# A change to a kernel

A Trainium2 kernel in Tile. Each change is traced through the code before it is run; then its result is given, and at the end why.

## The inputs

From the reference program:

~~~python
D_MODEL = 1024
BATCH = 1
SEQ = 256
DEPTH = 2
HEAD_DIM = 64
GDN_WIDTH = 3 * D_MODEL // 8
CONV_WIDTH = D_MODEL // 4
FOX_WIDTH = D_MODEL - GDN_WIDTH - CONV_WIDTH
MIX_WIDTH = GDN_WIDTH + CONV_WIDTH + FOX_WIDTH
GDN_HEADS = GDN_WIDTH // HEAD_DIM
FOX_HEADS = FOX_WIDTH // HEAD_DIM
GDN_SHORT_CONV = 4
GDN_CHUNK = 64
CONV_KERNEL = 31
FOX_BLOCK = 128
FFN_DENSE = ((8 * D_MODEL // 3 + 127) // 128) * 128
N_EXPERTS = 8
TOP_K = 2
FFN_EXPERT = 7 * D_MODEL // 2
MOE_BLOCK = 128
N_DENSE = (DEPTH + 1) // 2
N_MOE = DEPTH // 2
DEEPNORM_ALPHA = (2 * DEPTH) ** 0.25
DEEPNORM_BETA = (8 * DEPTH) ** -0.25
LN_EPS = 1e-5
NORM_EPS = 1e-6
IN_SIZES = (GDN_WIDTH, GDN_WIDTH, GDN_WIDTH, GDN_HEADS, GDN_HEADS, GDN_WIDTH,
            2 * CONV_WIDTH,
            FOX_WIDTH, FOX_WIDTH, FOX_WIDTH, FOX_HEADS)
IN_COLS = sum(IN_SIZES)
kernel_name = 'hybrid_gdn_conformer_fox_moe_deepnorm'
~~~

The reference program's inputs, by name, type and shape:

~~~text
x: float32 [1, 256, 1024]
w_in: float32 [2, 1024, 3218]
mix_scale: float32 [2, 1024]
w_out: float32 [2, 1024, 1024]
gdn_conv_w: float32 [2, 4, 1152]
gdn_a_log: float32 [2, 6]
gdn_dt_bias: float32 [2, 6]
gdn_norm_w: float32 [2, 64]
cnv_dw_w: float32 [2, 31, 256]
cnv_dw_b: float32 [2, 256]
cnv_ln_g: float32 [2, 256]
cnv_ln_b: float32 [2, 256]
fox_f_bias: float32 [2, 6]
ln_mix_g: float32 [2, 1024]
ln_mix_b: float32 [2, 1024]
ln_ffn_g: float32 [2, 1024]
ln_ffn_b: float32 [2, 1024]
ffn_w1: float32 [1, 1024, 2816]
ffn_w3: float32 [1, 1024, 2816]
ffn_w2: float32 [1, 2816, 1024]
moe_router: float32 [1, 1024, 8]
moe_w1: float32 [1, 8, 1024, 3584]
moe_w3: float32 [1, 8, 1024, 3584]
moe_w2: float32 [1, 8, 3584, 1024]
~~~

## The kernel

This version passes the check below. Parts that the changes do not touch are left out, as marked.

~~~python
from contextlib import ExitStack, nullcontext
import concourse.bass as bass
import concourse.tile as tile
from concourse import mybir
from concourse._compat import with_exitstack
F32 = mybir.dt.float32
F32R = mybir.dt.float32r
I32 = mybir.dt.int32
AF = mybir.ActivationFunctionType
OP = mybir.AluOpType
AX = mybir.AxisListType
PSUM = bass.MemoryType.PSUM
D = 1024
SEQ = 256
NB = 2
HD = 64
H = 6
# ... lines 18 to 23 stand in the diff
ORDER = 'TQVGFKkRCab'
TURNS = [None] + [0] * 21
FFN_DENSE = 2816
FFN_EXPERT = 3584
NE = 8
ALPHA = 4.0 ** 0.25
LN_EPS = 1e-5
NORM_EPS = 1e-6
BIG = 1.0e30
C_Q, C_K, C_V, C_DEC, C_GATE, C_GLU = 0, 384, 768, 1152, 1164, 1548
C_FQ, C_FK, C_FV = 2060, 2444, 2828
R_C4, R_C31, R_CB, R_LG, R_LB, R_MS, R_NW, R_ROWS = 0, 36, 98, 100, 102, 104, 112, 113
@with_exitstack
def tile_hybrid_decoder(ctx: ExitStack, tc: tile.TileContext, x_in, w_in, mix_scale, w_out, gdn_conv_w,
                        gdn_a_log, gdn_dt_bias, gdn_norm_w, cnv_dw_w, cnv_dw_b, cnv_ln_g, cnv_ln_b,
                        fox_f_bias, ln_mix_g, ln_mix_b, ln_ffn_g, ln_ffn_b, ffn_w1, ffn_w3, ffn_w2,
                        moe_router, moe_w1, moe_w3, moe_w2, out, stop=None):
    nc = tc.nc
    V, S, G, T = nc.vector, nc.scalar, nc.gpsimd, nc.tensor
    cst = ctx.enter_context(tc.tile_pool(name="cst", bufs=1))
    wp = {"more": None, "n": 0,
          "base": ctx.enter_context(tc.tile_pool(name="wgt", bufs=1, side="right", reuse_waits="tile"))}
    WB = (3, 2, 2)
    def more_weights(name):
        stack = ctx.enter_context(ExitStack())
        wp["more"] = stack.enter_context(tc.tile_pool(name=name, bufs=1, side="right", reuse_waits="tile"))
        wp["stack"] = stack
    def fewer_weights():
        wp["stack"].close()
        wp["more"] = None
    iot = cst.tile([128, 128], F32, name="iot")
    G.iota(iot, pattern=[[1, 128]], base=0, channel_multiplier=-1, allow_small_or_imprecise_dtypes=True)
    ident = cst.tile([128, 128], F32, name="ident")
    V.tensor_scalar(ident, iot, 0.0, None, op0=OP.is_equal)
    upper = cst.tile([128, 128], F32, name="upper")
    V.tensor_scalar(upper, iot, 0.0, None, op0=OP.is_ge)
    supper = cst.tile([128, 128], F32, name="supper")
    V.tensor_scalar(supper, iot, 0.0, None, op0=OP.is_gt)
    ones = cst.tile([128, 128], F32, name="ones")
    V.memset(ones, 1.0)
    bd = cst.tile([128, 128], F32, name="bd")
    V.memset(bd, 0.0)
    V.memset(bd[:64, :64], 1.0)
    V.memset(bd[64:, 64:], 1.0)
    ubd = cst.tile([128, 128], F32, name="ubd")
    V.tensor_mul(ubd, upper, bd)
    tmp_stack = ctx.enter_context(ExitStack())
    tmp = tmp_stack.enter_context(tc.tile_pool(name="tmp", bufs=1, side="right"))
    jp = tmp.tile([128, 64], F32, name="jp")
    up64 = cst.tile([128, 64], F32, name="up64")
    id64 = cst.tile([128, 64], F32, name="id64")
    msk_dt = cst.tile([128, 64], F32, name="msk_dt")
    for p in range(2):
        V.tensor_copy(jp[64 * p:64 * p + 64], iot[64 * p:64 * p + 64, 64 * p:64 * p + 64])
    V.tensor_scalar(up64, jp, 0.0, None, op0=OP.is_ge)
    V.tensor_scalar(id64, jp, 0.0, None, op0=OP.is_equal)
    V.tensor_scalar(msk_dt, up64, 2.0 * BIG, -BIG, op0=OP.mult, op1=OP.add)
    ci = tmp.tile([128, 64], I32, name="ci")
    ri = tmp.tile([128, 64], I32, name="ri")
    G.iota(ci, pattern=[[1, 64]], base=0, channel_multiplier=0)
    G.iota(ri, pattern=[[0, 64]], base=0, channel_multiplier=1)
    V.tensor_scalar(ri, ri, 63, None, op0=OP.bitwise_and)
    V.tensor_tensor(ri, ri, ci, op=OP.bitwise_xor)
    xr = tmp.tile([128, 64], F32, name="xr")
    V.tensor_copy(xr, ri)
    xlo_ = tmp.tile([128, 64], F32, name="xlo_")
    V.tensor_scalar(xlo_, jp, 0.0, None, op0=OP.is_lt)
    V.tensor_mul(xlo_, xlo_, xr)
    lvl = []
    for k in range(6):
        m = cst.tile([128, 64], F32, name=f"lvl{k}")
        V.tensor_scalar(m, xlo_, float(2 ** (k + 1)), None, op0=OP.is_lt)
        V.scalar_tensor_tensor(m, xlo_, float(2 ** k), m, op0=OP.is_ge, op1=OP.mult)
        lvl.append(m)
    lvl0t = cst.tile([128, 64], F32, name="lvl0t")
    V.tensor_scalar(lvl0t, jp, 0.0, None, op0=OP.is_gt)
    V.tensor_mul(lvl0t, lvl0t, xr)
    V.tensor_scalar(lvl0t, lvl0t, 1.0, None, op0=OP.is_equal)
    tmp_stack.close()
    fmask = cst.tile([128, 384], F32, name="fmask")
    V.tensor_scalar(fmask[:, 0:128], iot, 0.0, BIG, op0=OP.is_gt, op1=OP.mult)
    V.memset(fmask[:, 128:256], 0.0)
    V.tensor_copy(fmask[:, 256:384], fmask[:, 0:128])
    mhalf = cst.tile([128, 16], F32, name="mhalf")
    V.memset(mhalf, -0.5)
    xt = cst.tile([128, NB, D], F32, name="xt")
    for b in range(NB):
        nc.sync.dma_start(xt[:, b, :], x_in[0, b * 128:(b + 1) * 128, :])
    par, small = [], []
    for l in range(2):
        pt = cst.tile([128, 128], F32, name=f"par{l}")
        sm = cst.tile([128, 18], F32, name=f"small{l}")
        par.append(pt)
        small.append(sm)
    rt = cst.tile([128, 8, NE], F32, name="rt")
    def load_params(l, q):
        rows = cst.tile([R_ROWS, 128], F32, name="rows", tag="rows", bufs=1)
        q.dma_start(rows[R_C4:R_C31], gdn_conv_w[l].rearrange("k (i c) -> (k i) c", c=128))
        for i, t in enumerate((gdn_a_log, gdn_dt_bias, fox_f_bias)):
            q.dma_start(small[l][:, 6 * i:6 * i + 6],
                        bass.AP(tensor=t.tensor, offset=t.offset + l * H, ap=[[0, 128], [1, H]]))
        q.dma_start(rows[R_C31:R_CB], cnv_dw_w[l].rearrange("k (i c) -> (k i) c", c=128))
        q.dma_start(rows[R_CB:R_LG], cnv_dw_b[l].rearrange("(i c) -> i c", c=128))
        q.dma_start(rows[R_LG:R_LB], cnv_ln_g[l].rearrange("(i c) -> i c", c=128))
        q.dma_start(rows[R_LB:R_MS], cnv_ln_b[l].rearrange("(i c) -> i c", c=128))
        q.dma_start(rows[R_MS:R_NW], mix_scale[l].rearrange("(i c) -> i c", c=128))
        for s in range(2):
            q.dma_start(rows[R_NW:R_ROWS, 64 * s:64 * s + 64], gdn_norm_w[l].rearrange("(o c) -> o c", o=1))
        return rows
    def turn_params(l, rows, p):
        T.transpose(p[:, :R_ROWS], rows, ident[:R_ROWS, :R_ROWS])
        V.tensor_copy(par[l][:, :R_ROWS], p[:, :R_ROWS])
        V.tensor_scalar(par[l][:, R_MS:R_MS + 3], par[l][:, R_MS:R_MS + 3], par[l][:, R_NW:R_NW + 1], None,
                        op0=OP.mult)
        V.tensor_scalar(par[l][:, R_C31:R_CB], par[l][:, R_C31:R_CB], 0.5, None, op0=OP.mult)
        S.activation(small[l][:, 0:6], small[l][:, 0:6], AF.Exp)
        V.tensor_scalar(small[l][:, 0:6], small[l][:, 0:6], -1.0, None, op0=OP.mult)
    def bcast_row(dst, src_row):
        nc.gpsimd.dma_start(dst, bass.AP(tensor=src_row.tensor, offset=src_row.offset, ap=[[0, 128], [1, D]]))
    rows_ = [load_params(0, nc.scalar), None]
# ... lines 144 to 160 stand in the diff
            T.matmul(o, a[0], b[0], start=first and i == 0, stop=False)
            if wide:
                T.matmul(o, a[1], b[0], start=False, stop=False)
            else:
                T.matmul(o, a[0], b[1], start=False, stop=False)
        for i, (a, b) in enumerate(terms):
            if wide:
                T.matmul(o, a[0], b[1], start=False, stop=last and i == n - 1)
            else:
                T.matmul(o, a[1], b[0], start=False, stop=last and i == n - 1)
    def rsqrt_small(dst, src, n, eps, scale, pool):
        V.tensor_scalar(dst, src, scale, eps, op0=OP.mult, op1=OP.add)
        G.tensor_tensor(dst, dst, mhalf[:, :n], op=OP.pow)
    xhl = [cst.tile([128, 8, SEQ], F32R, name=n) for n in ("xth", "xtl")]
    def transpose_x(b, mk):
        for g in range(2):
            p = mk()
            for j in range(4):
                k = 4 * g + j
                T.transpose(p[:, j * 128:(j + 1) * 128], xt[:, b, k * 128:(k + 1) * 128], ident)
            pv = p.rearrange("p (j t) -> p j t", j=4)
            hi = xhl[0][:, 4 * g:4 * g + 4, b * 128:(b + 1) * 128]
            lo = xhl[1][:, 4 * g:4 * g + 4, b * 128:(b + 1) * 128]
            S.activation(hi, pv, AF.Copy)
            V.tensor_sub(lo, pv, hi.bitcast(F32))
    def layer_norm_block(b, y, gam, bet, lp):
        xb = xt[:, b, :]
        r = lp.tile([128, D], F32, name="lnr", tag="lnr", bufs=2) if y else xb
        for h, yy in enumerate(y or ()):
            V.scalar_tensor_tensor(r[:, 512 * h:512 * h + 512], xb[:, 512 * h:512 * h + 512], ALPHA, yy,
                                   op0=OP.mult, op1=OP.add)
        st = lp.tile([128, 2, 6], F32, name="lnst", tag="lnst", bufs=2)
        for h in range(2):
            V.bn_stats(st[:, h, :], r[:, 512 * h:512 * h + 512])
        mv = lp.tile([128, 2], F32, name="lnmv", tag="lnmv", bufs=2)
        V.bn_aggr(mv, st)
        rs = lp.tile([128, 1], F32, name="lnrs", tag="lnrs", bufs=2)
        rsqrt_small(rs, mv[:, 1:2], 1, LN_EPS, 1.0, lp)
        V.scalar_tensor_tensor(r, r, mv[:, 0:1], gam, op0=OP.subtract, op1=OP.mult)
        V.scalar_tensor_tensor(xb, r, rs, bet, op0=OP.mult, op1=OP.add)
    def store_x(src):
        for b in range(NB):
            nc.sync.dma_start(out[0, b * 128:(b + 1) * 128, :], src[:, b, :])
    def mixer(l):
        W = w_in[l].rearrange("(j p) c -> p j c", p=128)
        P = par[l]
        if wp["more"]:
            fewer_weights()
        with ExitStack() as es:
            mp = es.enter_context(tc.tile_pool(name=f"mixed{l}", bufs=1, reuse_waits="tile"))
            ps = es.enter_context(tc.tile_pool(name=f"mps{l}", bufs=1, space=PSUM, reuse_waits="tile"))
            inner = es.enter_context(ExitStack())
            gp = inner.enter_context(tc.tile_pool(name=f"mix{l}", bufs=1, reuse_waits="tile"))
# ... lines 214 to 223 left out
            mix = [mp.tile([128, 8, SEQ], F32R, name=n, tag=n) for n in ("mxh", "mxl")]
            def put_mixed(i, t, src, f):
                hi, lo = mix[0][:, i, t], mix[1][:, i, t]
                S.activation(hi, src, AF.Copy, scale=f)
                V.scalar_tensor_tensor(lo, src, f, hi.bitcast(F32), op0=OP.mult, op1=OP.subtract)
            turns = []
            def in_turn():
                k = turns.pop(0) if turns else None
                return nullcontext() if k is None else tc.issue_after(chain[min(k, len(chain) - 1)])
            def proj_tiles(c0, n, use):
                i = 0
                while i < n:
                    k = min(2, n - i)
                    w = load(W[:, :, c0 + 128 * i:c0 + 128 * (i + k)], 8, 128 * k)
                    for a in range(k):
                        p = pj()
                        with in_turn():
                            mm3(p[:, :SEQ], [((w[0][:, j, a * 128:a * 128 + 128], w[1][:, j, a * 128:a * 128 + 128]),
                                              (xhl[0][:, j, :], xhl[1][:, j, :])) for j in range(8)],
                                True, True, False)
                        use(i + a, p[:, :SEQ])
                    i += k
            def proj_tok(c0, n, use):
                w = load(W[:, :, c0:c0 + n], 8, n)
                for b in range(NB):
                    p = pj()
                    t = slice(b * 128, b * 128 + 128)
                    with in_turn():
                        mm3(p[:, :n], [((xhl[0][:, j, t], xhl[1][:, j, t]), (w[0][:, j, :], w[1][:, j, :]))
# ... lines 253 to 255 left out
            gs = gp.tile([128, NB, GW], F32, name="gs")
            def use_dz(b, p):
                V.tensor_copy(dz[:, b, :], p[:, 0:12])
                S.activation(gs[:, b, 0:244], p[:, 12:256], AF.Silu)
            proj_tok(C_DEC, 256, use_dz)
            sm = small[l]
            def softplus(dst, z, n):
                e = gp.tile([128, NB, 6], F32, name="spe", tag="spe", bufs=2)
                V.scalar_tensor_tensor(e, z, -1.0, z, op0=OP.mult, op1=OP.min)
                S.activation(e, e, AF.Exp)
                S.activation(e, e, AF.Ln, bias=1.0)
                V.scalar_tensor_tensor(dst, z, 0.0, e, op0=OP.max, op1=OP.add)
            gg = gp.tile([128, NB, H], F32, name="gg")
            V.tensor_add(dz[:, :, 0:6], dz[:, :, 0:6], sm[:, None, 6:12].to_broadcast([128, NB, H]))
            softplus(gg, dz[:, :, 0:6], 6)
            V.tensor_mul(gg, gg, sm[:, None, 0:6].to_broadcast([128, NB, H]))
            bet = gp.tile([128, NB, H], F32, name="bet")
            S.activation(bet, dz[:, :, 6:12], AF.Exp, scale=-1.0)
# ... lines 274 to 277 left out
            for b in range(NB):
                T.matmul(pg[:, 12 * b:12 * b + 6], ubd, gg[:, b, :], start=True, stop=True)
                T.matmul(pg[:, 12 * b + 6:12 * b + 12], bd, gg[:, b, :], start=True, stop=True)
            V.tensor_copy(gcs.rearrange("p b k h -> p (b k h)"), pg[:, :24])
            egc = gp.tile([128, NB, H], F32, name="egc")
            S.activation(egc, gcs[:, :, 0, :], AF.Exp)
            egd = gp.tile([128, NB, H], F32, name="egd")
            V.tensor_sub(egd, gcs[:, :, 1, :], gcs[:, :, 0, :])
            S.activation(egd, egd, AF.Exp)
            egl = gp.tile([128, 4, 3], F32, name="egl")
            pg = g1()
            for b in range(NB):
                for p in range(2):
                    for hp in range(2):
                        T.matmul(pg[64 * hp:64 * hp + 64, 3 * (2 * b + p):3 * (2 * b + p) + 3],
                                 bd[:, 64 * p:64 * p + 64], gg[:, b, hp::2], start=True, stop=True)
            S.activation(egl.rearrange("p c i -> p (c i)"), pg[:, :12], AF.Exp)
            DT = []
            for b in range(NB):
                r = gp.tile([128, H, 64], F32, name="drow", tag="sc", bufs=4)
                G.tensor_mul(r, up64[:, None, :].to_broadcast([128, H, 64]),
                             gg[:, b, :, None].to_broadcast([128, H, 64]))
                p = g1()
                T.matmul(p[:, :384], bd, r.rearrange("p h c -> p (h c)"), start=True, stop=True)
                d = gp.tile([128, H, 64], F32, name="dt", tag="dt", bufs=2)
                V.tensor_sub(d, p[:, :384].rearrange("p (h c) -> p h c", h=H),
                             gcs[:, b, 0, :, None].to_broadcast([128, H, 64]))
                V.tensor_tensor(d, d, msk_dt[:, None, :].to_broadcast([128, H, 64]), op=OP.min)
                S.activation(d, d, AF.Exp)
                DT.append(d)
            def short_conv(g, keep):
                def use(i, p):
                    ch = 3 * g + i
                    cv = gp.tile([128, SEQ], F32, name="cv", tag="cv", bufs=6)
                    c = R_C4 + 27 + ch
                    S.activation(cv, p, AF.Copy, scale=P[:, c:c + 1])
# ... lines 314 to 357 left out
            for b in range(NB):
# ... lines 359 to 362 left out
                kn = scaled(kt[b], rk[b], "kn", "sc", 4)
# ... lines 364 to 372 left out
            def in_chunk(b, left, name):
                p = g1(), g1()
                for h in range(H):
                    hp, i = h % 2, h // 2
                    hs = slice(64 * hp, 64 * hp + 64)
# ... lines 378 to 497 left out
            def fox_heads(tiles):
                for i in tiles:
# ... lines 500 to 505 left out
                    for hp in range(2):
                        h = 2 * i + hp
                        hs = slice(64 * hp, 64 * hp + 64)
# ... lines 509 to 526 left out
                        pt = f1()
# ... lines 528 to 541 left out
            def recurrence():
# ... lines 543 to 562 left out
                for b in range(NB):
# ... lines 564 to 566 left out
                    for c in range(2):
# ... lines 568 to 571 left out
                        else:
                            pve, pvo = g1(), g1()
                            for h in range(H):
                                hp, i = h % 2, h // 2
                                hs = slice(64 * hp, 64 * hp + 64)
# ... lines 577 to 582 left out
                            for h in range(H):
                                hp, i = h % 2, h // 2
                                hs = slice(64 * hp, 64 * hp + 64)
# ... lines 586 to 590 left out
                        if n < 3:
# ... lines 592 to 600 left out
                            else:
                                V.tensor_mul(sn, ST, egl[:, n, :, None].to_broadcast([128, 3, 64]))
# ... lines 603 to 611 left out
                    OA.append(o)
            steps = dict(R=recurrence, Q=queries, V=values, G=glu, C=long_conv, F=fox_values, K=lambda: fox_qk(0, 2),
# ... lines 614 to 617 left out
            for b in range(NB):
                sq = gp.tile([128, H, HD], F32, name="osq", tag="sc", bufs=4)
                S.activation(sq, OA[b], AF.Square)
# ... lines 621 to 624 left out
                V.tensor_mul(og, OA[b], gs[:, b, :].rearrange("p (h d) -> p h d", h=H))
# ... lines 626 to 628 left out
                for i in range(3):
                    T.transpose(p[:, 128 * i:128 * i + 128], ov[:, 128 * i:128 * i + 128], ident)
                    put_mixed(i, slice(128 * b, 128 * b + 128), p[:, 128 * i:128 * i + 128],
                              P[:, R_MS + i:R_MS + 1 + i])
            for b in range(NB):
                p = f1()
                for i in range(2):
                    T.transpose(p[:, 128 * i:128 * i + 128], ca[:, i, b * 128:b * 128 + 128], ident)
                st = gp.tile([128, 6], F32, name="cst", tag="cst", bufs=2)
# ... lines 638 to 645 left out
                for i in range(2):
                    T.transpose(p[:, 128 * i:128 * i + 128], cn[:, 128 * i:128 * i + 128], ident)
                m = gp.tile([128, 2, 128], F32, name="mb", tag="mb", bufs=2)
                for i in range(2):
                    S.activation(m[:, i, :], p[:, 128 * i:128 * i + 128], AF.Silu,
                                 bias=P[:, R_LB + i:R_LB + i + 1], scale=P[:, R_LG + i:R_LG + i + 1])
                    put_mixed(3 + i, slice(128 * b, 128 * b + 128), m[:, i, :], P[:, R_MS + 3 + i:R_MS + 4 + i])
            inner.close()
            more_weights(f"more{l}")
            gp = es.enter_context(tc.tile_pool(name=f"ln{l}", bufs=1, reuse_waits="tile"))
            gam = gp.tile([128, D], F32, name="gam")
            bta = gp.tile([128, D], F32, name="bta")
            bcast_row(gam, ln_mix_g[l])
            bcast_row(bta, ln_mix_b[l])
            WO = w_out[l].rearrange("(k p) d -> p k d", p=128)
            py = [[pj(), pj()], [g1(), g1()]]
            wo = [load(WO[:, 2 * k:2 * k + 2, :], 2, D, ("base", "more")[k // 2]) for k in range(4)]
            for b in range(NB):
                t = slice(b * 128, b * 128 + 128)
                for k, (hi, lo) in enumerate(wo):
                    for hf in range(2):
                        cc = slice(512 * hf, 512 * hf + 512)
                        mm3(py[b][hf], [((mix[0][:, 2 * k + q, t], mix[1][:, 2 * k + q, t]),
                                         (hi[:, q, cc], lo[:, q, cc])) for q in range(2)], k == 0, k == 3, True)
                layer_norm_block(b, py[b], gam, bta, gp)
# ... lines 671 to 674 left out
    xh, xl = [t.rearrange("p a b -> p (a b)").rearrange("p (b d) -> p b d", b=NB) for t in xhl]
    logits = cst.tile([128, NB, NE], F32, name="logits")
    def route(b, mk, lp):
        xT = lp.tile([128, 8, 128], F32, name="xT", tag="xT", bufs=2)
        for g in range(2):
            p = mk()
            for j in range(4):
                k = 4 * g + j
                T.transpose(p[:, 128 * j:128 * j + 128], xt[:, b, 128 * k:128 * k + 128], ident)
            pv = p.rearrange("p (j t) -> p j t", j=4)
            if g == 0:
                S.activation(xT[:, 0:4, :], pv, AF.Copy)
# ... lines 687 to 689 left out
        for j in range(8):
            T.matmul(p[:, :NE], xT[:, j, :], rt[:, j, :], start=(j == 0), stop=(j == 7))
        V.tensor_copy(logits[:, b, :], p[:, :NE])
        split(xt[:, b, :], xh[:, b, :], xl[:, b, :])
    def dense_ffn(l):
        li = l // 2
        W1 = ffn_w1[li].rearrange("(j p) f -> p j f", p=128)
        W3 = ffn_w3[li].rearrange("(j p) f -> p j f", p=128)
        W2 = ffn_w2[li].rearrange("(k p) d -> p k d", p=128)
        with ExitStack() as es:
            gp = es.enter_context(tc.tile_pool(name="ffn", bufs=1, reuse_waits="tile"))
            ps = es.enter_context(tc.tile_pool(name="fps", bufs=1, space=PSUM, reuse_waits="tile"))
            gam = gp.tile([128, D], F32, name="gam")
            bta = gp.tile([128, D], F32, name="bta")
            bcast_row(gam, ln_ffn_g[l])
            bcast_row(bta, ln_ffn_b[l])
            py = [[ps.tile([128, 512], F32, name="py", tag="py", bufs=4) for hf in range(2)] for b in range(NB)]
            nf = FFN_DENSE // 128
            def down(w2, hs, g, bs=range(NB)):
                for b in bs:
                    t = slice(b * 128, b * 128 + 128)
                    for hf in range(2):
                        cc = slice(512 * hf, 512 * hf + 512)
                        mm3(py[b][hf], [((hh[:, t], hl[:, t]), (w2[0][:, a, cc], w2[1][:, a, cc]))
                                        for a, (hh, hl) in enumerate(hs)], g == 0, g == nf // 2 - 1, True)
            pend = None
            for g in range(nf // 2):
                w1 = load(W1[:, :, 256 * g:256 * g + 256], 8, 256)
                w3 = load(W3[:, :, 256 * g:256 * g + 256], 8, 256)
                hs = []
                for a in range(2):
                    ph = ps.tile([128, 2, SEQ], F32, name="ph", tag="ph", bufs=4)
                    for m, w in ((0, w1), (1, w3)):
                        mm3(ph[:, m, :], [((w[0][:, j, a * 128:a * 128 + 128], w[1][:, j, a * 128:a * 128 + 128]),
                                           (xhl[0][:, j, :], xhl[1][:, j, :])) for j in range(8)], True, True, False)
                    h = gp.tile([128, SEQ], F32, name="h", tag="h", bufs=3)
                    S.activation(h, ph[:, 0, :], AF.Silu)
                    V.tensor_mul(h, h, ph[:, 1, :])
                    hh = gp.tile([128, SEQ], F32R, name="hh", tag="hh", bufs=5)
                    hl = gp.tile([128, SEQ], F32R, name="hl", tag="hl", bufs=5)
                    split(h, hh, hl)
                    hs.append((hh, hl))
                if pend and g < nf // 2 - 1:
                    down(*pend)
                    pend = None
                w2 = load(W2[:, 2 * g:2 * g + 2, :], 2, D)
                last, pend = pend, (w2, hs, g)
            for b in range(NB):
                for pd in (last, pend):
                    down(*pd, [b])
                layer_norm_block(b, py[b], gam, bta, gp)
                transpose_x(b, lambda: ps.tile([128, 512], F32, name="pxT", tag="ph", bufs=4))
    def moe(l):
        li = l // 2
        with ExitStack() as es:
            gp = es.enter_context(tc.tile_pool(name="moe", bufs=1, reuse_waits="tile"))
            ps = es.enter_context(tc.tile_pool(name="eps", bufs=1, space=PSUM, reuse_waits="tile"))
            def t1():
# ... lines 748 to 757 stand in the diff
            G.iota(later, pattern=[[1, NE], [-1, NE]], base=0, channel_multiplier=0,
                   allow_small_or_imprecise_dtypes=True)
            V.tensor_scalar(later, later, 0.0, None, op0=OP.is_gt)
            e_idx = gp.tile([128, NE], F32, name="e_idx")
            G.iota(e_idx, pattern=[[1, NE]], base=0, channel_multiplier=0, allow_small_or_imprecise_dtypes=True)
            sq = [128, NE, NE]
            def ranks(dst, v, n):
                sh = [128, n, NE, NE]
                other = v[:, :, None, :].to_broadcast(sh)
                own = v[:, :, :, None].to_broadcast(sh)
# ... lines 768 to 771 left out
                V.tensor_mul(eq, eq, later[:, None].to_broadcast(sh))
                V.tensor_add(gt, gt, eq)
                V.tensor_reduce(dst, gt, axis=AX.X, op=OP.add)
            rank = gp.tile([128, NB, NE], F32, name="rank")
            ranks(rank, logits, NB)
            V.tensor_scalar(sel, rank, 2.0, None, op0=OP.is_lt)
            p = t1()
            T.matmul(p[:, 0:NE], supper, sel[:, 0, :], start=True, stop=True)
            T.matmul(p[:, NE:2 * NE], ones, sel[:, 0, :], start=True, stop=False)
            T.matmul(p[:, NE:2 * NE], supper, sel[:, 1, :], start=False, stop=True)
            T.matmul(p[:, 2 * NE:3 * NE], ones, sel[:, 0, :], start=True, stop=False)
            T.matmul(p[:, 2 * NE:3 * NE], ones, sel[:, 1, :], start=False, stop=True)
            pos = gp.tile([128, NB, NE], F32, name="pos")
            V.scalar_tensor_tensor(pos, p[:, :2 * NE].rearrange("p (b e) -> p b e", b=NB), 1.0, sel,
                                   op0=OP.add, op1=OP.mult)
            V.tensor_scalar(pos, pos, -1.0, None, op0=OP.add)
            cnt = gp.tile([128, NE], F32, name="cnt")
            V.tensor_copy(cnt, p[:, 2 * NE:3 * NE])
            slots = gp.tile([128, SEQ], F32, name="slots")
            G.iota(slots, pattern=[[1, SEQ]], base=0, channel_multiplier=0, allow_small_or_imprecise_dtypes=True)
            posj = gp.tile([128, NB, NE], F32, name="posj")
            gatej = gp.tile([128, NB, NE], F32, name="gatej")
            def gather(k, g, pos=posj):
                oh = gp.tile([128, NB, 128], F32R, name="oh", tag="oh", bufs=2)
                for b in range(NB):
                    V.tensor_scalar(oh[:, b, :], slots[:, 128 * g:128 * g + 128], pos[:, b, k:k + 1], None,
                                    op0=OP.is_equal)
                pt = t1()
                for b in range(NB):
# ... lines 801 to 809 stand in the diff
                            kk = 4 * q + j
# ... lines 811 to 819 stand in the diff
                    cc = slice(512 * hf, 512 * hf + 512)
                    yh = gp.tile([128, 512], F32R, name="yh", tag="yh", bufs=2)
                    yl = gp.tile([128, 512], F32R, name="yl", tag="yl", bufs=2)
                    split(gr["y"][hf], yh, yl)
                    for b in range(NB):
                        p = t1()
                        T.matmul(p, gr["ohT"][:, b, :], yh, start=True, stop=False)
                        T.matmul(p, gr["ohT"][:, b, :], yl, start=False, stop=True)
                        V.scalar_tensor_tensor(xt[:, b, cc], p, gatej[:, b, k:k + 1], xt[:, b, cc],
                                               op0=OP.mult, op1=OP.add)
# ... lines 830 to 888 stand in the diff
            V.tensor_sub(gate, logits, mx[:, :, 0:1].to_broadcast([128, NB, NE]))
            S.activation(gate, gate, AF.Exp)
            V.tensor_mul(gate, gate, sel)
            V.tensor_reduce(mx[:, :, 1:2], gate, axis=AX.X, op=OP.add)
            V.reciprocal(mx[:, :, 1:2], mx[:, :, 1:2])
            V.tensor_mul(gate, gate, mx[:, :, 1:2].to_broadcast([128, NB, NE]))
            for b in range(NB):
                S.activation(xt[:, b, :], xt[:, b, :], AF.Copy, scale=ALPHA)
            key = gp.tile([128, 1, NE], F32, name="key")
            V.tensor_copy(key[:, 0, :], cnt)
            V.memset(key[:, :, 0:1], 1.0e6)
            erank = gp.tile([128, 1, NE], F32, name="erank")
            ranks(erank, key, 1)
            job = gp.tile(sq, F32, name="job")
            V.tensor_tensor(job, erank.to_broadcast(sq), e_idx[:, :, None].to_broadcast(sq),
                            op=OP.is_equal)
            by = gp.tile(sq, F32, name="by")
            def by_job(dst, v):
                V.tensor_mul(by, job, v[:, None, :].to_broadcast(sq))
                V.tensor_reduce(dst, by, axis=AX.X, op=OP.add)
            order = gp.tile([128, 2 * NE + 1], F32, name="order")
            by_job(order[:, 0:NE], e_idx)
            for b in range(NB):
                by_job(posj[:, b, :], pos[:, b, :])
                by_job(gatej[:, b, :], gate[:, b, :])
            by_job(order[:, NE:2 * NE], cnt)
            V.tensor_tensor(order[:, 2 * NE:], order[:, NE:NE + 1], order[:, NE + 2:NE + 3], op=OP.max)
            V.tensor_tensor(order[:, 2 * NE:], order[:, 2 * NE:], order[:, NE + 3:NE + 4], op=OP.max)
            order_i = gp.tile([128, 2 * NE + 1], I32, name="order_i")
# ... lines 918 to 932 stand in the diff
        return store_x(xt)
    rows_[1] = load_params(1, nc.gpsimd)
    dense_ffn(0)
    if stop == "ffn0":
        return store_x(xt)
    mixer(1)
    if stop == "mix1":
        return store_x(xt)
    moe(1)
    store_x(xt)
_INS = ['x', 'w_in', 'mix_scale', 'w_out', 'gdn_conv_w', 'gdn_a_log', 'gdn_dt_bias', 'gdn_norm_w', 'cnv_dw_w',
        'cnv_dw_b', 'cnv_ln_g', 'cnv_ln_b', 'fox_f_bias', 'ln_mix_g', 'ln_mix_b', 'ln_ffn_g', 'ln_ffn_b',
        'ffn_w1', 'ffn_w3', 'ffn_w2', 'moe_router', 'moe_w1', 'moe_w3', 'moe_w2']
_OUTS = [((1, 256, 1024), 'float32')]
def kernel(**inputs):
    import numpy as _np
    import concourse.bacc as _bacc
    import concourse.tile as _tile
    from concourse import mybir as _mybir
    from concourse.bass_utils import run_bass_kernel_spmd as _run
    nc = _bacc.Bacc("TRN2", target_bir_lowering=False, num_devices=1)
    arrays, args = {}, []
    for name in _INS:
        a = _np.ascontiguousarray(inputs[name])
        arrays[f"in_{name}_dram"] = a
        args.append(nc.dram_tensor(f"in_{name}_dram", a.shape, _mybir.dt.from_np(a.dtype), kind="ExternalInput").ap())
    for i, (shape, dtype) in enumerate(_OUTS):
        dt = _mybir.dt.from_np(_np.dtype(dtype))
        args.append(nc.dram_tensor(f"out_{i}_dram", shape, dt, kind="ExternalOutput").ap())
    with _tile.TileContext(nc, schedule_with_timeline_sim=True) as tc:
        tile_hybrid_decoder(tc, *args)
    r = _run(nc, [arrays], core_ids=[0])
    return r.results[0]["out_0_dram"]
~~~

## The check

Each version is built for the chip and then run in the instruction-level simulator with its race detector on. The run must end, and the outputs must be finite and agree with the reference within bounds. A version can fail by a data race, a semaphore race, a deadlock, NaN or inf, wrong values, a read of memory that it has not written, or a refusal by the build. The simulator fills memory that was never written with NaN and refuses most reads of bytes that still belong to an earlier tile. Tile gives a tile its slot at its first write; tiles of one tag take their slots in the order in which the code first writes them, while other ready work may be reordered; a deadlock over slots is found when the kernel is built.

## Change 1, to the kernel above

~~~diff
--- before.py
+++ after.py
@@ -18,6 +18,7 @@
 GW = 384
 CW = 256
 CK = 31
+HB = 3
 POOL_TAPS = 8
 PB = dict(pj=2, g1=3, f1=3)
 PL, PO = 'pj', 'g1'
@@ -144,17 +145,25 @@
     def split(src, hi, lo):
         S.activation(hi, src, AF.Copy)
         V.tensor_sub(lo, src, hi.bitcast(F32))
-    def load(src, a, b, which=None):
+    def stage(src, a, b, which=None):
         if which is None:
             which = ("base", "more")[wp["n"] % 2] if wp["more"] else "base"
             wp["n"] += 1
-        t = []
-        for name, n, dt in zip(("w", "whi", "wlo"), WB, (F32, F32R, F32R)):
-            x = wp[which].tile([128, 2048], dt, name=name, tag=name, bufs=n)
-            t.append(x[:, :a * b].rearrange("p (a b) -> p a b", a=a))
-        nc.sync.dma_start(t[0], src)
-        split(*t)
-        return t[1:]
+        t = wp[which].tile([128, 2048], F32, name="w", tag="w", bufs=WB[0])
+        t = t[:, :a * b].rearrange("p (a b) -> p a b", a=a)
+        nc.sync.dma_start(t, src)
+        return which, t
+    def parts(staged, to=None):
+        which, w = staged
+        which = to or which
+        r = []
+        for name, n in (("whi", WB[1]), ("wlo", WB[2])):
+            t = wp[which].tile([128, 2048], F32R, name=name, tag=name, bufs=n)
+            r.append(t[:, :w.shape[1] * w.shape[2]].rearrange("p (a b) -> p a b", a=w.shape[1]))
+        split(w, *r)
+        return r
+    def load(*args):
+        return parts(stage(*args))
     def mm3(o, terms, first, last, wide):
         n = len(terms)
         for i, (a, b) in enumerate(terms):
@@ -748,10 +757,6 @@
                 return ps.tile([128, 512], F32, name="t1", tag="t1", bufs=2)
             def t2():
                 return ps.tile([128, 512], F32, name="ph", tag="ph", bufs=2)
-            gam = gp.tile([128, D], F32, name="gam")
-            bta = gp.tile([128, D], F32, name="bta")
-            bcast_row(gam, ln_ffn_g[l])
-            bcast_row(bta, ln_ffn_b[l])
             sel = gp.tile([128, NB, NE], F32, name="sel")
             gate = gp.tile([128, NB, NE], F32, name="gate")
             later = gp.tile([128, NE, NE], F32, name="later")
@@ -801,9 +806,8 @@
                     T.transpose(pt[:, 128 * b:128 * b + 128], oh[:, b, :].bitcast(F32), ident)
                 ohT = gp.tile([128, NB, 128], F32R, name="ohT", tag="ohT", bufs=3)
                 V.tensor_copy(ohT, pt[:, :256].rearrange("p (b t) -> p b t", b=NB))
-                xg = []
-                for src, nm in ((xh, "xgh"), (xl, "xgl")):
-                    d = gp.tile([128, 8, 128], F32R, name=nm, tag=nm, bufs=3)
+                xg = gp.tile([128, 8, 2, 128], F32R, name="xg", tag="xg", bufs=3)
+                for i, src in enumerate((xh, xl)):
                     for q in range(2):
                         p = t1()
                         for j in range(4):
@@ -811,9 +815,34 @@
                             for b in range(NB):
                                 T.matmul(p[:, 128 * j:128 * j + 128], src[:, b, 128 * kk:128 * kk + 128],
                                          oh[:, b, :], start=(b == 0), stop=(b == NB - 1))
-                        S.activation(d[:, 4 * q:4 * q + 4, :], p.rearrange("p (j t) -> p j t", j=4), AF.Copy)
-                    xg.append(d)
-                return {"k": k, "x": xg, "ohT": ohT}
+                        S.activation(xg[:, 4 * q:4 * q + 4, i, :], p.rearrange("p (j t) -> p j t", j=4), AF.Copy)
+                return {"k": k, "x": xg, "oh": oh, "ohT": ohT, "packed": False}
+            def pack(gr):
+                oh = gp.tile([128, NB, 2, 64], F32, name="oh2")
+                V.tensor_copy(oh, gr["oh"][:, :, None, 0:64].bitcast(F32).to_broadcast([128, NB, 2, 64]))
+                x = gp.tile([128, 8, 2, 64], F32R, name="xp")
+                V.tensor_copy(x, gr["x"][:, :, :, 0:64])
+                pt = t1()
+                for b in range(NB):
+                    T.transpose(pt[:, 128 * b:128 * b + 128], oh[:, b].rearrange("p s t -> p (s t)"), ident)
+                ohT = gp.tile([128, NB, 128], F32R, name="ohT", tag="ohT", bufs=3)
+                V.tensor_copy(ohT, pt[:, :256].rearrange("p (b t) -> p b t", b=NB))
+                return dict(gr, x=x, ohT=ohT, packed=True)
+            def flat(a):
+                return a.rearrange("p s t -> p (s t)")
+            def mm_packed(o, terms, first, last):
+                n = len(terms)
+                for i, (a, b) in enumerate(terms[:-1]):
+                    T.matmul(o, flat(a), b[0], start=first and i == 0, stop=False)
+                for a, b in terms:
+                    T.matmul(o[:64], a[:, 0, :], b[1], start=False, stop=False)
+                a, b = terms[-1]
+                T.matmul(o, flat(a), b[0], start=first and n == 1, stop=last)
+            def sum_parts(p, name):
+                t = gp.tile([64, 256], F32, name=name, tag=name, bufs=1)
+                S.activation(t, p[64:], AF.Copy)
+                V.tensor_add(t, t, p[:64])
+                return t
             def scatter(gr):
                 k = gr["k"]
                 for hf in range(2):
@@ -830,59 +859,95 @@
             def rows(w, e):
                 w = w[li, e:e + 1] if isinstance(e, int) else w[li, bass.ds(e, 1)]
                 return w.rearrange("o (j p) f -> p (o j) f", p=128)
-            def first(gs, W, f0):
+            def first(gs, W, f0, get):
                 n = 512 // len(gs)
                 p = t2()
                 k = 8 // (3 - len(gs))
                 for j in range(0, 8, k):
-                    hi, lo = load(W[:, j:j + k, f0:f0 + n], k, n)
+                    hi, lo = get(W[:, j:j + k, f0:f0 + n], k, n)
                     for i, gr in enumerate(gs):
-                        mm3(p[:, n * i:n * i + n], [((gr["x"][0][:, j + q, :], gr["x"][1][:, j + q, :]),
-                                                     (hi[:, q, :], lo[:, q, :])) for q in range(k)],
-                            j == 0, j + k == 8, True)
+                        o, x = p[:, n * i:n * i + n], gr["x"]
+                        if gr["packed"]:
+                            mm_packed(o, [(x[:, j + q], (hi[:, q, :], lo[:, q, :])) for q in range(k)],
+                                      j == 0, j + k == 8)
+                        else:
+                            mm3(o, [((x[:, j + q, 0, :], x[:, j + q, 1, :]), (hi[:, q, :], lo[:, q, :]))
+                                    for q in range(k)], j == 0, j + k == 8, True)
                 return p
-            def second(gs, hT, W2, k0, start, stop):
+            def second(gs, hT, W2, k0, start, stop, get):
                 nt = 4 // len(gs)
                 if start:
                     for gr in gs:
                         gr["y"] = [ps.tile([128, 512], F32, name="py", tag="py", bufs=4) for hf in range(2)]
                 for q in range(0, nt, 2):
-                    hi, lo = load(W2[:, k0 + q:k0 + q + 2, :], 2, D)
-                    for i, gr in enumerate(gs):
-                        ts = [slice((i * nt + q + k) * 128, (i * nt + q + k) * 128 + 128) for k in range(2)]
+                    hi, lo = get(W2[:, k0 + q:k0 + q + 2, :], 2, D)
+                    for gr, ht in zip(gs, hT):
                         for hf in range(2):
                             cc = slice(512 * hf, 512 * hf + 512)
-                            mm3(gr["y"][hf], [((hT[0][:, t], hT[1][:, t]), (hi[:, k, cc], lo[:, k, cc]))
-                                              for k, t in enumerate(ts)], start and q == 0, stop and q + 2 == nt, True)
+                            w = [(hi[:, k, cc], lo[:, k, cc]) for k in range(2)]
+                            if gr["packed"]:
+                                mm_packed(gr["y"][hf], [(ht[:, q + k], w[k]) for k in range(2)],
+                                          start and q == 0, stop and q + 2 == nt)
+                            else:
+                                mm3(gr["y"][hf], [((ht[:, 0, q + k, :], ht[:, 1, q + k, :]), w[k]) for k in range(2)],
+                                    start and q == 0, stop and q + 2 == nt, True)
                 if stop:
                     for gr in gs:
                         scatter(gr)
-            def run(jobs, groups=None):
-                pend = nxt = None
-                groups = groups or [gather(jobs[0][1], g) for g in jobs[0][2]]
-                for i, (e, k, gs) in enumerate(jobs):
-                    W1, W3, W2 = rows(moe_w1, e), rows(moe_w3, e), rows(moe_w2, e)
-                    n = 512 // len(gs)
-                    nf = FFN_EXPERT // n
-                    for f in range(nf):
-                        p1 = first(groups, W1, n * f)
-                        p3 = first(groups, W3, n * f)
+            def expert(e, groups, pend, get, ahead=None):
+                W1, W3, W2 = rows(moe_w1, e), rows(moe_w3, e), rows(moe_w2, e)
+                n = 512 // len(groups)
+                m = n // 128
+                nf = FFN_EXPERT // n
+                made = None
+                for f in range(nf):
+                    p1 = first(groups, W1, n * f, get)
+                    p3 = first(groups, W3, n * f, get)
+                    hs = []
+                    for i, gr in enumerate(groups):
+                        a, b, w = p1[:, n * i:n * i + n], p3[:, n * i:n * i + n], 128
+                        if gr["packed"]:
+                            a, b, w = sum_parts(a, "pa"), sum_parts(b, "pb"), 64
                         h = gp.tile([128, 512], F32, name="h", tag="h", bufs=2)
-                        S.activation(h, p1, AF.Silu)
-                        V.tensor_mul(h, h, p3)
-                        if pend:
-                            second(*pend)
+                        h = h[:w, :n]
+                        S.activation(h, a, AF.Silu)
+                        V.tensor_mul(h, h, b)
+                        hs.append(h)
+                    if pend:
+                        second(*pend)
+                    hT = []
+                    ht = gp.tile([128, 1024], F32R, name="hT", tag="hT", bufs=2)
+                    for i, (gr, h) in enumerate(zip(groups, hs)):
+                        w = h.shape[0]
                         pt = t1()
-                        for q in range(4):
-                            T.transpose(pt[:, 128 * q:128 * q + 128], h[:, 128 * q:128 * q + 128], ident)
-                        hh = gp.tile([128, 512], F32R, name="hh", tag="hh", bufs=2)
-                        hl = gp.tile([128, 512], F32R, name="hl", tag="hl", bufs=2)
-                        split(pt, hh, hl)
-                        pend = (groups, (hh, hl), W2, n // 128 * f, f == 0, f == nf - 1)
-                        if f == nf - 3 and i + 1 < len(jobs):
-                            nxt = [gather(jobs[i + 1][1], g) for g in jobs[i + 1][2]]
-                    groups = nxt
-                second(*pend)
+                        for q in range(m):
+                            T.transpose(pt[:, w * q:w * q + w], h[:, 128 * q:128 * q + 128], ident[:w, :w])
+                        t = ht[:, 512 * i:512 * i + 2 * w * m]
+                        src = pt[:, :w * m].rearrange("p (q t) -> p q t", q=m)
+                        if gr["packed"]:
+                            t = t.rearrange("p (q s t) -> p q s t", q=m, s=2)
+                            split(src, t[:, :, 0, :], t[:, :, 1, :])
+                        else:
+                            t = t.rearrange("p (s q t) -> p s q t", q=m, s=2)
+                            split(src, t[:, 0], t[:, 1])
+                        hT.append(t)
+                    pend = (groups, hT, W2, m * f, f == 0, f == nf - 1, get)
+                    if f == nf - 3 and ahead:
+                        made = ahead()
+                return pend, made
+            def run(ks, g, groups=None, ahead=None):
+                pend, nxt = None, groups or [gather(ks[0], g)]
+                for k, kn in zip(ks, ks[1:] + [None]):
+                    pend, nxt = expert(experts[k], nxt, pend, load,
+                                       ahead if kn is None else lambda: [gather(kn, g)])
+                return pend, nxt
+            def whole_job(groups, ready):
+                ready = list(ready)
+                def get(*src):
+                    if not ready:
+                        return load(*src, "more")
+                    return ready.pop(0) if len(ready) > 1 else parts(ready.pop(0), "more")
+                second(*expert(experts[1], groups, None, get)[0])
             first_job = gather(0, 0, pos)
             mx = gp.tile([128, NB, 2], F32, name="mx")
             V.tensor_reduce(mx[:, :, 0:1], logits, axis=AX.X, op=OP.max)
@@ -918,15 +983,28 @@
             V.tensor_copy(order_i, order)
             over = nc.values_load(order_i[0:1, 2 * NE:2 * NE + 1], min_val=0, max_val=SEQ,
                                   skip_runtime_bounds_check_because="a count of 256 tokens")
+            many = nc.values_load(order_i[0:1, NE + 1:NE + 2], min_val=0, max_val=SEQ,
+                                  skip_runtime_bounds_check_because="a count of 256 tokens")
             experts = [0] + [nc.values_load(order_i[0:1, k:k + 1], engines=[mybir.EngineType.SP], min_val=0,
                                             max_val=NE - 1,
                                             skip_runtime_bounds_check_because="a rank of 8 experts")
                              for k in range(1, NE)]
-            run([(experts[k], k, [0, 1] if k == 1 else [0]) for k in range(NE)], [first_job])
+            pend, big = run([k for k in range(NE) if k != 1], 0, [first_job], lambda: [gather(1, 0), gather(1, 1)])
+            second(*pend)
+            W1, W3 = [rows(w, experts[1]) for w in (moe_w1, moe_w3)]
+            ready = [stage(w, 8, 256, "base") for w in (W1[:, :, 0:256], W3[:, :, 0:256], W1[:, :, 256:512])]
+            ready[:2] = [parts(t) for t in ready[:2]]
+            gb = gp.tile([128, 2, D], F32, name="gb", tag="xg", bufs=3)
+            bcast_row(gb[:, 0, :], ln_ffn_g[l])
+            bcast_row(gb[:, 1, :], ln_ffn_b[l])
+            with tc.If(many < 193) as few:
+                whole_job([big[0], pack(big[1])], ready)
+            with few.Else():
+                whole_job(big, ready)
             with tc.If(over > 128):
-                run([(experts[k], k, [1]) for k in (0, 2, 3)])
+                second(*run([0, 2, 3], 1)[0])
             for b in range(NB):
-                layer_norm_block(b, None, gam, bta, gp)
+                layer_norm_block(b, None, gb[:, 0, :], gb[:, 1, :], gp)
     nc.gpsimd.dma_start(rt, moe_router[0].rearrange("(j p) e -> p j e", p=128))
     mixer(0)
     if stop == "mix0":
~~~

### Trace

1. Hunks in order.
 - `HB = 3`: a new name, unused in the printed lines.
 - `load` becomes `stage` (tag `w`, one DMA) plus `parts` (tags `whi`, `wlo`, `split`).
 - `gam`/`bta` leave the MoE pool.
 - `xgh`/`xgl` become one `xg` [128, 8, 2, 128], bufs 3.
 - `pack`, `mm_packed` and `sum_parts` are new, with tiles `oh2`, `xp`, `pa`, `pb` and another `ohT`.
 - `first`, `second`, `expert`, `run` and `whole_job` are rewritten, with tag `hT` for `hh`/`hl`.
 - Job 1 moves after the others, into `tc.If(many < 193)`/`Else`, with staged weights. `gb` under tag `xg` holds the norm rows.

2. `load(*args)` is `parts(stage(*args))`. First writes: DMA to `w`, Copy to `whi`, subtract to `wlo`, as before. For `(8, 256)`, `t` is [128, 8, 256], and `w.shape[1] * w.shape[2]` = 2048. `which` is passed along, so the parts land in the same pool. `HB` touches nothing.

3. `xg` layout. `xg[:, 4 * q:4 * q + 4, i, :]` for i=0,1 and q=0,1 covers all 8×2×128 elements. `x[:, j + q, 0, :]` is hi and `1` is lo, matching `enumerate((xh, xl))`. Written fully before any read.

4. PSUM flags in `first`. One group: n=512, k=8//2=4, j=0 then 4, start only at j==0, stop at j==4. Two groups: n=256, k=8, one trip of j. Columns 0:256 run their whole accumulation; then the start of group 1 on 256:512 clears the bank's bits. Does that break group 0? The Trainium skill's PSUM page says bits are cleared and not data, and group 0 receives no further matmul, so its sums stand.

5. `mm_packed`, 8 terms. Terms 0..6: `flat(a)` is [128, 128], hi in columns 0:64 and lo in 64:128, so output rows 0:64 hold hi·bhi and rows 64:128 lo·bhi; start is on term 0. Then `T.matmul(o[:64], a[:, 0, :], b[1], start=False...)` adds hi·blo to rows 0:64, whose bits the flat write set. The last flat term adds its piece with stop. In `second` there are 2 terms, so the start term is again terms[0], and `n == 1` never arises. The three products match `mm3`.

6. `sum_parts`: ScalarE copies PSUM partitions 64..127 into an SBUF tile at 0..63; VectorE adds that tile and `p[:64]`. Only one tensor input is in PSUM, so the two-PSUM-input limit is not met. `a` becomes [64, 256], `h[:64, :256]` is written by Silu from `pa` and multiplied by `pb`. `pa` and `pb` are bufs 1, freed by those reads before the next f.

7. `hT`. One group: m=4, w=128, `ht[:, 0:1024]` viewed (s q t); `ht[:, 0, q + k, :]` with q=0,2 and k=0,1 reaches q 0..3. Two groups: m=2; group 0 uses 0:512; packed group 1 uses 512:768 viewed (q s t) with t=64, so `ht[:, q + k]` is [128, 2, 64], as `flat` expects. The transpose of h[:64, 128 columns] with `ident[:64, :64]` gives [128, 64] at columns 64q, and `src` reads 0:128. All written before read.

8. `pack`. `oh` [128, 2, 128] is viewed with a middle None, 64 columns, broadcast twice: slots 128..191 duplicated. The transpose gives `ohT` rows 0:64 and 64:128 equal. In `scatter`, the contraction over 128 partitions adds y's hi rows and its lo·whi rows, which is the wanted sum. Are 64 slots enough? `many` is order column NE+1, the count of job 1; below 193, positions reach 191, local slot 63. Unselected tokens have position -1 and match none. If the count is at most 128, the one-hots are zero. `oh` is read as F32, and `xp` is a same-dtype F32R copy, so it stays a rounded producer for the matmul.

9. Indices. `run` takes ks [0,2,...,7]; `zip(ks, ks[1:] + [None])` gives kn=2 first, 5 after 4, None at 7. `lambda: [gather(kn, g)]` runs inside the same trip, so kn is current. At k=7, f=4 (nf=7), `ahead` gathers (1,0) and (1,1). `pend` carries seven fields ending in `get`, matching `second`. `second(*pend)` finishes job 7 before job 1.

10. Slots across that point. `xg`: job 7, big0, big1 occupy three; job 6's last read was its own f=6. `ohT`: job 6's scatter falls in job 7's f=0, ahead of f=4, so three suffice. `oh`: two slots, both big ones. `gb`, the fourth `xg`, takes job 7's slot after f=6's matmuls, which precede it. `pack`'s `ohT` takes job 7's slot, released by its scatter. Can the later run starve? `gb` holds one; gather(0,1) and gather(2,1) take big0's and big1's, free after both branches; gather(3,1) reuses job 0's. No cycle.

11. `gb` size: 2×1024×4 = 8192 bytes; `xg` 8×2×128×4 = 8192. Equal. The pool loses 8 KiB (`gam`, `bta`); `hT` 2×4 KiB equals `hh`+`hl`; new: `pa`+`pb` 2 KiB, `oh2` 1 KiB, `xp` 4 KiB. Net shrink of 1 KiB. Both `gb` halves are written by `bcast_row` before the final norm.

12. PSUM pool: `t1` 2, `ph` 2, `py` 4 = 8 banks. Job 1 takes four `py`; earlier ones were released by scatters.

13. `whole_job` order. Requests at two groups: f=0 W1[0:256], W3[0:256]; f=1 W1[256:512], then W3, then W2 of f=0. `ready` holds exactly the first three in that order. `len(ready) > 1` returns parts for the first two; the third is split into "more". `list(ready)` gives each branch its own copy. Base slots: three `w`, two `whi`, two `wlo`, equal to WB = (3, 2, 2); everything inside a branch uses "more", so nothing waits on base tiles held open. No wait cycle.

14. Branch legality. `few.Else()` directly follows its If. `pack` is evaluated inside the If, so its tiles belong to that branch only; Else reads big's own tiles. `many` is loaded from `order_i` after its copy, on all engines like `over`. Whether the register budget holds one more value is not shown; the growth is one per engine. Scatter order over xt changes only the order of fp32 additions.

15. Weighing: no fault found. The riskiest new access is `gb` in a recycled `xg` slot together with tiles shared by both branches; it is closed by job 7's last `first` and by `bufs=3` against the live count. Residual risk lies in the builder's handling of tiles across If/Else and registers. The forecast is a pass.

Verdict before the run: it passes the check (chance of passing: 82 in 100).

### Result

The version deadlocked.

~~~text
DeadlockException: Deadlock detected!
Tile xg_17511 (needed by I-17502, BassTileConditionalBlock from kernel.py::1004) is waiting for a slot of tag 'xg' (without tag= or offset=, a tile's tag is its name) of pool 'moe' (bufs=3); only 1 of that tag's slots is held (by gb_13213), but this control-flow block can't start until as many are free as its body uses.
If the tiles on a line above must be live at the same time, raise bufs= for their tag or give some of them another tag.
  line 1040, in kernel: with _tile.TileContext(nc, schedule_with_timeline_sim=True) as tc:
~~~

## Trying a fix

The message says the conditional block from `kernel.py::1004` needs slots of tag `xg` in pool `moe` (bufs=3), one is held by `gb_13213`, and the block cannot start until as many are free as its body uses. The body of `tc.If(over > 128)` is `run([0, 2, 3], 1)`, which calls `gather` three times and so uses three `xg` slots. `gb` is first written before it and last read by `layer_norm_block` after it. Two slots are free, three are needed, and `gb` cannot be released first. Step 10 let `gather(3,1)` reuse a slot inside the block, but the block can't start until as many are free as its body uses. The `gb` line set it off. A repair that keeps the block's body as it is must leave all three free at entry. Writing `gb` after the block does so without the 8 KiB that a fourth slot or a separate tag costs. The If/Else bodies gather nothing; their one `ohT` in `pack` finds job 7's slot free.

~~~diff
--- before.py
+++ after.py
@@ -995,7 +995,4 @@
             ready = [stage(w, 8, 256, "base") for w in (W1[:, :, 0:256], W3[:, :, 0:256], W1[:, :, 256:512])]
             ready[:2] = [parts(t) for t in ready[:2]]
-            gb = gp.tile([128, 2, D], F32, name="gb", tag="xg", bufs=3)
-            bcast_row(gb[:, 0, :], ln_ffn_g[l])
-            bcast_row(gb[:, 1, :], ln_ffn_b[l])
             with tc.If(many < 193) as few:
                 whole_job([big[0], pack(big[1])], ready)
@@ -1004,4 +1001,7 @@
             with tc.If(over > 128):
                 second(*run([0, 2, 3], 1)[0])
+            gb = gp.tile([128, 2, D], F32, name="gb", tag="xg", bufs=3)
+            bcast_row(gb[:, 0, :], ln_ffn_g[l])
+            bcast_row(gb[:, 1, :], ln_ffn_b[l])
             for b in range(NB):
                 layer_norm_block(b, None, gb[:, 0, :], gb[:, 1, :], gp)
~~~

At the entry of the `over` block, the `xg` tiles of job 7 and of both groups of job 1 have had their last reads, so three slots can be free. `gb` then takes a slot after the block, and both halves are written before the norm. No space is added: 8192 bytes in a slot of 8192. The remaining risk is a second fault that the deadlock hid, in the packed matmuls or in tiles shared by both branches. Chance of passing: 85 in 100.

The patched version passed the check.

The run confirms that `gb` was what kept the `over` block from starting: with its first write moved, the build ends and the check passes. Which branch of `tc.If(many < 193)` ran depends on input values that are not printed, so the pass alone does not show that the packed path was executed. The patched version was not run on a chip. The patch cures the fault. It gives up loading the norm rows ahead of job 1: `bcast_row` now follows the `over` block. Untagged tiles for `gb` would keep that early load for 8 KiB, if they fit.

## Why change 1 failed

By the message, this control-flow block can't start until as many `xg` slots are free as its body uses, so a tile read after the block must not hold one that the body needs. Before the change the same three gathers fitted `xgh` and `xgl`, each `bufs=3`: no tile of those tags was read after the block, and `gam` and `bta` had names of their own.

On a chip. The build stops while the instructions are being ordered, so no program exists and nothing reaches a chip.

The trace in hindsight. Step 10 went wrong. Its closing words "No cycle" assume that slots are handed over one at a time inside the conditional, as in straight-line code. The sum to make was of the slots held across the block and the slots its body uses: 1 + 3 exceeds 3.

Step 15 repeats the error: it names `gb` as the riskiest access and closes it by "`bufs=3` against the live count", a count that ignores the block. Step 14 checked the conditionals for syntax, values and tile scope, but not for the slots each body needs.

The byte sums in step 11 recount correctly. Room was not the fault, and the patched version adds none: it moves the first write of `gb` past the block.

To carry over. When a tile that is read after a `tc.If` block is moved onto a tag that the block's body also uses, add the tiles held across the block to the slots the body uses and compare the sum with `bufs`. Reuse of slots inside the body does not lower what the block needs free at its start in a case like this one.
